# Final stage: Fourier gate rows loaded early on semaphores of their own, and the last group's weight and gated-row splits reordered

A Trainium2 kernel in raw Bass, reviewed for correctness before it was run.

## The reference

~~~python
import jax, jax.numpy as jnp
from jax import lax
import numpy as np
D_MODEL = 1024
BATCH = 1
SEQ = 2048
DEPTH = 1
CTX_LEN = 256
GRID_W = 64
EXPAND = 2
MIX_WIDTH = EXPAND * D_MODEL
HGRN_WIDTH = MIX_WIDTH // 2
FOURIER_WIDTH = MIX_WIDTH - HGRN_WIDTH
HGRN_HEAD_DIM = 128
HGRN_HEADS = HGRN_WIDTH // HGRN_HEAD_DIM
FOURIER_GROUPS = 4
FOURIER_GROUP_DIM = FOURIER_WIDTH // FOURIER_GROUPS
IN_WIDTH = 5 * HGRN_WIDTH + 2 * FOURIER_WIDTH
CHUNK = 32
POS_BASE = 10000.0
EPS = 1e-6
F_MIN = 1e-6
kernel_name = "hybrid_hgrn2_fnet_prefix"
F32 = jnp.float32
def rmsnorm(x, w):
    xf = x.astype(F32)
    y = xf * lax.rsqrt(jnp.mean(xf * xf, axis=-1, keepdims=True) + EPS)
    return (y * w.astype(F32)).astype(x.dtype)
def sincos_2d(length, dim):
    rows = length // GRID_W
    row = jnp.repeat(jnp.arange(rows, dtype=F32), GRID_W)
    col = jnp.tile(jnp.arange(GRID_W, dtype=F32), rows)
    quarter = dim // 4
    omega = jnp.power(POS_BASE, -jnp.arange(quarter, dtype=F32) / quarter)
    def axis_code(p):
        ang = p[:, None] * omega[None, :]
        return jnp.concatenate([jnp.sin(ang), jnp.cos(ang)], axis=-1)
    return jnp.concatenate([axis_code(row), axis_code(col)], axis=-1)
def to_heads(t):
    return t.reshape(t.shape[:-1] + (HGRN_HEADS, HGRN_HEAD_DIM))
def split_proj(p):
    a = HGRN_WIDTH
    return jnp.split(p, [a, 2 * a, 3 * a, 4 * a, 5 * a, 5 * a + FOURIER_WIDTH], axis=-1)
def layer_lower_bounds(lower_bounds):
    p = jax.nn.softmax(lower_bounds.astype(F32), axis=1)
    return jnp.cumsum(p, axis=1) - p[:, :1]
def forget_gate(z, lb):
    z = z.astype(F32)
    lb = lb.reshape(HGRN_HEADS, HGRN_HEAD_DIM)
    k = (1.0 - lb) * jax.nn.sigmoid(-z)
    log_f = jnp.log(jnp.maximum(1.0 - k, F_MIN))
    return k, log_f
def chunk_scan(q, k, v, log_f, s0):
    b_, length, h, _ = q.shape
    dv = v.shape[-1]
    n = length // CHUNK
    def blocks(t):
        return t.reshape(b_, n, CHUNK, h, t.shape[-1]).transpose(1, 0, 3, 2, 4)
    tri = jnp.tril(jnp.ones((CHUNK, CHUNK), dtype=bool))[:, :, None]
    def step(state, inp):
        qc, kc, vc, gc = inp
        bcum = jnp.cumsum(gc, axis=2)
        o_inter = jnp.einsum("bhtd,bhde->bhte", qc * jnp.exp(bcum), state)
        rel = jnp.where(tri, bcum[:, :, :, None, :] - bcum[:, :, None, :, :], 0.0)
        decay = jnp.where(tri, jnp.exp(rel), 0.0)
        scores = jnp.einsum("bhtd,bhsd,bhtsd->bhts", qc, kc, decay)
        o_intra = jnp.einsum("bhts,bhse->bhte", scores, vc)
        b_end = bcum[:, :, -1:, :]
        state = state * jnp.exp(b_end)[:, :, 0, :, None] + jnp.einsum(
            "bhsd,bhse->bhde", kc * jnp.exp(b_end - bcum), vc)
        return state, o_inter + o_intra
    s_final, o = lax.scan(step, s0, (blocks(q), blocks(k), blocks(v), blocks(log_f)))
    return o.transpose(1, 0, 3, 2, 4).reshape(b_, length, h, dv), s_final
def final_state(k, v, log_f):
    bcum = jnp.cumsum(log_f, axis=1)
    w = k * jnp.exp(bcum[:, -1:] - bcum)
    return jnp.einsum("bthd,bthe->bhde", w, v)
def fourier_mix(u, w_four, b_four):
    b_, length, _ = u.shape
    ug = u.astype(F32).reshape(b_, length, FOURIER_GROUPS, FOURIER_GROUP_DIM)
    spec = jnp.fft.fftn(ug, axes=(1, 3), norm="ortho").real
    y = jnp.einsum("blgc,gcd->blgd", spec, w_four.astype(F32)).reshape(b_, length, FOURIER_WIDTH)
    return (y + b_four.astype(F32)).astype(u.dtype)
def mix_stream(h, w_in, lb_f, lb_b, s0_f, s0_b, hn_w, w_four, b_four, w_out):
    p = h @ w_in
    i_in, z_f, z_b, q_in, gate_a, u_f, gate_f = split_proj(p)
    v = to_heads(i_in).astype(F32)
    q = jax.nn.silu(to_heads(q_in).astype(F32))
    k_f, g_f = forget_gate(to_heads(z_f), lb_f)
    k_b, g_b = forget_gate(to_heads(z_b), lb_b)
    o_f, s_f = chunk_scan(q, k_f, v, g_f, s0_f)
    flip = lambda t: jnp.flip(t, axis=1)
    o_b, s_b = chunk_scan(flip(q), flip(k_b), flip(v), flip(g_b), s0_b)
    o = o_f + flip(o_b)
    o = o * lax.rsqrt(jnp.mean(o * o, axis=-1, keepdims=True) + EPS)
    o = o * hn_w.astype(F32).reshape(HGRN_HEADS, HGRN_HEAD_DIM)
    y_a = o.reshape(h.shape[:-1] + (HGRN_WIDTH,)).astype(h.dtype) * jax.nn.silu(gate_a)
    y_f = fourier_mix(u_f, w_four, b_four) * jax.nn.silu(gate_f)
    out = jnp.concatenate([y_a, y_f], axis=-1) @ w_out
    return out, s_f, s_b
def context_final_states(h, w_in, lb_f, lb_b):
    p = h @ w_in[:, :3 * HGRN_WIDTH]
    i_in, z_f, z_b = jnp.split(p, [HGRN_WIDTH, 2 * HGRN_WIDTH], axis=-1)
    v = to_heads(i_in).astype(F32)
    k_f, g_f = forget_gate(to_heads(z_f), lb_f)
    k_b, g_b = forget_gate(to_heads(z_b), lb_b)
    flip = lambda t: jnp.flip(t, axis=1)
    return final_state(k_f, v, g_f), final_state(flip(k_b), flip(v), flip(g_b))
def setup_inputs(seed: int = 0) -> dict:
    key = jax.random.key(seed)
    ks = jax.random.split(key, 14)
    d = D_MODEL
    nrm = lambda k, s: jax.random.normal(k, s, dtype=F32)
    return {
        "x": nrm(ks[0], (BATCH, SEQ, d)),
        "c": nrm(ks[1], (BATCH, d)),
        "ctx": nrm(ks[2], (BATCH, CTX_LEN, d)),
        "c_ctx": nrm(ks[3], (d,)),
        "norm_w": 1.0 + 0.02 * nrm(ks[4], (DEPTH, d)),
        "w_ada": 0.5 * d ** -0.5 * nrm(ks[5], (DEPTH, d, 3 * d)),
        "b_ada": 0.01 * nrm(ks[6], (DEPTH, 3 * d)),
        "w_in": d ** -0.5 * nrm(ks[7], (DEPTH, d, IN_WIDTH)),
        "lower_bounds": 1.0 + 0.1 * nrm(ks[8], (2, DEPTH, HGRN_WIDTH)),
        "hgrn_norm_w": 1.0 + 0.02 * nrm(ks[9], (DEPTH, HGRN_WIDTH)),
        "w_fourier": FOURIER_GROUP_DIM ** -0.5 * nrm(ks[10], (DEPTH, FOURIER_GROUPS, FOURIER_GROUP_DIM, FOURIER_GROUP_DIM)),
        "b_fourier": 0.01 * nrm(ks[11], (DEPTH, FOURIER_WIDTH)),
        "w_out": MIX_WIDTH ** -0.5 * nrm(ks[12], (DEPTH, MIX_WIDTH, d)),
        "final_norm_w": 1.0 + 0.02 * nrm(ks[13], (d,)),
    }
def reference(x, c, ctx, c_ctx, norm_w, w_ada, b_ada, w_in, lower_bounds, hgrn_norm_w,
              w_fourier, b_fourier, w_out, final_norm_w):
    b_, length, d = x.shape
    x = x + sincos_2d(length, d).astype(x.dtype)[None]
    lbs = layer_lower_bounds(lower_bounds)
    sc = jax.nn.silu(c)
    scc = jax.nn.silu(c_ctx)
    zero = jnp.zeros((b_, HGRN_HEADS, HGRN_HEAD_DIM, HGRN_HEAD_DIM), dtype=F32)
    for l in range(DEPTH):
        shift, scale, gate = jnp.split(sc @ w_ada[l] + b_ada[l], 3, axis=-1)
        shift_c, scale_c, gate_c = jnp.split(scc @ w_ada[l] + b_ada[l], 3, axis=-1)
        hc = rmsnorm(ctx, norm_w[l]) * (1.0 + scale_c) + shift_c
        if l < DEPTH - 1:
            out_c, s_f, s_b = mix_stream(hc, w_in[l], lbs[0, l], lbs[1, l], zero, zero,
                                         hgrn_norm_w[l], w_fourier[l], b_fourier[l], w_out[l])
        else:
            s_f, s_b = context_final_states(hc, w_in[l], lbs[0, l], lbs[1, l])
        hx = rmsnorm(x, norm_w[l]) * (1.0 + scale[:, None]) + shift[:, None]
        out_x, _, _ = mix_stream(hx, w_in[l], lbs[0, l], lbs[1, l], s_f, s_b,
                                 hgrn_norm_w[l], w_fourier[l], b_fourier[l], w_out[l])
        x = x + gate[:, None] * out_x
        if l < DEPTH - 1:
            ctx = ctx + gate_c * out_c
    return rmsnorm(x, final_norm_w)
_drawn_inputs = setup_inputs
def setup_inputs(seed=0):
    import zlib
    import numpy as np
    out = dict(_drawn_inputs(seed))
    spreads = {}
    factors = {'ctx': 51.148,
     'c_ctx': 64.0,
     'norm_w': 8.0,
     'b_ada': 8.0,
     'hgrn_norm_w': 27.864,
     'b_fourier': 51.017,
     'final_norm_w': 7.815}
    for name, (base, spread) in spreads.items():
        noise = np.random.default_rng([zlib.crc32(name.encode()), seed]).standard_normal(out[name].shape)
        drawn = base * np.exp(spread * noise) if base else spread * noise
        out[name] = __import__('jax').numpy.asarray(drawn.astype(out[name].dtype))
    for name, factor in factors.items():
        out[name] = (out[name] * factor).astype(out[name].dtype)
    return out
~~~

## The kernel before

This version passed the check below.

Parts that the change does not touch are left out, as marked.

~~~python
from contextlib import ExitStack
from dataclasses import dataclass
import concourse.bass as bass
import numpy as np
from concourse import mybir
from concourse.alu_op_type import AluOpType as ALU
F32 = mybir.dt.float32
F32R = mybir.dt.float32r
U8 = mybir.dt.uint8
ACT = mybir.ActivationFunctionType
AX = mybir.AxisListType
P = 128
D = 1024
SEQ = 2048
CTX = 256
GRID_W = 64
KT = D // P
HEADS = 8
HG = HEADS * P
FG = 4
FC = 256
FW = FG * FC
MIX = HG + FW
NT = SEQ // P
GRP = 512
NG = SEQ // GRP
TPG = GRP // P
EPS = 1e-6
F_MIN = 1e-6
COL_I, COL_ZF, COL_ZB, COL_Q, COL_GA, COL_U, COL_GF = (HG * 0, HG, 2 * HG, 3 * HG, 4 * HG, 5 * HG, 5 * HG + FW)
DMA = 16
# ... lines 32 to 46 left out
class Room:
# ... lines 48 to 58 left out
    def sb(self, name, shape, dt=F32):
        return self.stack.enter_context(self.nc.sbuf_tensor(f"{self.stage}_{name}", shape, dt))
# ... lines 61 to 65 left out
    def ps(self, name, shape=(P, GRP), dt=F32):
        return self.stack.enter_context(self.nc.psum_tensor(f"{self.stage}_{name}", list(shape), dt))
    def sem(self, name):
        s = self.stack.enter_context(self.nc.semaphore(f"{self.stage}_{name}"))
        self.sems.append(s)
        return s
PIECES = {
# ... lines 73 to 78 left out
OF_NEXT = ("query", "key_f", "key_b")
OF_THIS = ("gate_f", "gate_a")
W = 256
H_GROUP = KT * GRP * 4
N_BLOCKS = HG // W
KB = 1024
WORK = 78 * KB
HALF_LINE = 64
# ... lines 87 to 106 left out
def front(nc, block, r, work, spare, bank, x_rows, ctx_rows, w_ada, w_in, conds, b_ada, b_ada_cols, norm_w_cols, bounds_cols, row_codes, col_code, masks_in,
          ident, masks, one_minus_lb, h_base, h_hi, h_lo, states, value_rows, tokens, waves_even, waves_odd, waves_mid, middle, middle_col, pair_stored, mid_here, pieces, gate_row):
    H = D // 2
    CT = CTX // P
    NB = N_BLOCKS
    HC = KT * CTX * 4
    VALUE_BLOCK = (0, 1, 5, 14)
    BLOCK_V3, BLOCK_F, BLOCK_Q = 6, 12, 13
    HOME = (0, 1, 0, 0, 0, 0, 1, 1, 1, 1, 1, 1, 0, 1, 0)
    def block_c(h):
        return 2 + h if h < 3 else 4 + h
    EVENS, ODDS = 3, 2
    EVEN_N, ODD_N = (HALF + 2) // EVENS, HALF // ODDS
    E_STEPS, STEPS = EVENS * KT, (EVENS + ODDS) * KT
    FILLS = [*((0, f) for f in range(KT + 1)), (1, KT), *((1, f) for f in range(KT)), (2, KT), (2, 0), (3, KT), *((2, f) for f in range(1, KT))]
    WAVE_FILL = len(FILLS)
    FIRST_FILL = WAVE_FILL + (EVENS + ODDS) * FG
    UNITS = 3 * NG
    LAST_FILL = FIRST_FILL + UNITS
    WAVE_STORE = 3 * KT
    FIRST_STORE = WAVE_STORE + (EVENS + ODDS) * FG
    LAST_STORE = FIRST_STORE + UNITS
    WAVE_BANKS = (0, 1, 2, 3, 5, 6, 7)
# ... lines 130 to 135 left out
    T_FILLS = NG * KT
    E_ALL = T_FILLS + KT
    TILES = NT + CT
# ... lines 139 to 146 left out
    TMP = 3
# ... lines 148 to 224 left out
    PAIRS = 2 * KT
    def by_parity(dst, src):
        return ((dst[:, 0:GRP].rearrange("p (two m) -> p two m", two=2), src[:, 0:GRP].rearrange("p (m two) -> p two m", two=2)),
                (dst[:, GRP:HALF], src[:, GRP:HALF]))
# ... lines 229 to 277 left out
    def _(sp):
# ... lines 279 to 288 left out
        def load_block(at, p):
            wait_count(sp, lo_done, p)
            sp.dma_start(raw[:], w_view[:, :, at:at + W]).then_inc(w_here, DMA)
        def load_forget(h, p):
            wait_count(sp, lo_done, p)
            for d, c in enumerate((COL_ZF, COL_ZB)):
                sp.dma_start(raw[:, :, d * P:(d + 1) * P], w_view[:, :, c + h * P:c + (h + 1) * P]).then_inc(w_here, DMA)
        def load_wave_weights(k):
            if k >= 4:
# ... lines 298 to 361 left out
        sp.wait_ge(lo_done, BLOCK_Q)
        sp.dma_start(raw[:, :, 0:P], w_view[:, :, COL_Q:COL_Q + P]).then_inc(w_here, DMA)
        load_block(COL_I + 3 * W, VALUE_BLOCK[3])
    @block.vector
    def _(v):
# ... lines 367 to 392 left out
        def split_block(p, landed, size=W):
            b = HOME[p]
            v.wait_ge(w_here, landed * DMA)
            nc.vector.tensor_copy(hi[b][:, :, 0:size], raw[:, :, 0:size]).then_inc(hi_done, 1)
            v.wait_ge(hi_done, p + 1)
# ... lines 398 to 417 left out
        def pair_tokens(i):
# ... lines 419 to 424 left out
            nc.vector.tensor_tensor(there[:, 0:GRP], h_hi[3 - g][:, k, :].bitcast(F32), h_lo[3 - g][:, k, :].bitcast(F32),
                                    ALU.add).then_inc(summed, 1)
            v.wait_ge(summed, i + 1)
            if i == 0:
                v.wait_ge(row_set, 1)
            nc.vector.tensor_tensor(both[b][:], here[b][:], there[:, GRP:0:-1], ALU.add)
            nc.vector.tensor_tensor(here[b][:], here[b][:], there[:, GRP:0:-1], ALU.subtract).then_inc(paired, 1)
        def fold_wave_weights(k):
# ... lines 433 to 441 left out
            nc.vector.tensor_tensor(w_odd[k][:, :, 1:P], left, right, ALU.subtract)
            nc.vector.tensor_tensor(w_fold[k][:, :, 1:P], left, right, ALU.add).then_inc(w_folded, 1)
        def wave_weights_low(k):
            v.wait_ge(w_high_done, k + 1)
# ... lines 446 to 450 left out
        def mid_rows_low():
            v.wait_ge(mid_high_done, 4)
            low, high = (by_parity(mid_st[at:at + FG, :], mid_rows) for at in (2 * MID_AT, 0))
            for (dst, src), (rounded, _) in zip(low, high):
                nc.vector.tensor_tensor(dst, src, rounded.bitcast(F32), ALU.subtract).then_inc(mid_ready, 1)
        def tokens_low(s):
            odd, j, k = step_of(s)
# ... lines 458 to 573 left out
    def _(act):
# ... lines 575 to 632 left out
        def mid_rows_high():
            act.wait_ge(mid_cleared, 1)
            for i in range(2):
                for dst, src in by_parity(mid_st[i * MID_AT:i * MID_AT + FG, :], mid_rows):
                    nc.scalar.activation(dst, src, ACT.Copy).then_inc(mid_high_done, 1)
        def evacuate_middle(j):
            wait_step(act, KT * j + KT - 1)
# ... lines 640 to 780 left out
    def _(pe):
        def turn_rows(g, first=0, end=KT):
            for k in range(first, end):
                e = g * KT + k
# ... lines 785 to 990 left out
BASE = 8
MID = BASE // 2
LEVELS = (BASE, 16, 32, 64)
MASKED = 3
# ... lines 995 to 1020 left out
def heads(nc, block, r, front_room, work, spare, bank, handed, w_in, one_minus_lb, ident, masks, h_hi, h_lo, states, value_rows, scratch, o_rows):
    PROD, OPS, GATED, CHAIN, TOT = 8, 6, 7, 5, 5
    KEYS_T, INC, OUT = 6, 7, 8
    BANK_OF = (1, 2, 2, 2)
    PARTS = [slice(at, at + 32) for at in range(0, P, 32)]
    PIECE_SLOT = (0, 1, 0, 1, 0)
    PIECES_OF = [[(name, h + 1) for name in OF_NEXT] + [(name, h) for name in OF_THIS] for h in range(HEADS - 2)]
    PIECES_OF += [[(name, HEADS - 1) for name in OF_NEXT] + [("gate_f", HEADS - 2)],
                  [("gate_a", HEADS - 2)] + [(name, HEADS - 1) for name in OF_THIS]]
    EIGHT = (0, 1, 2, 3, 5, 7, 8, 9)
    SLOTS_OF = [[tuple(range(10))] * NG] * (HEADS - 2) + [[EIGHT] * NG, [EIGHT] * (NG - 1) + [()]]
    FIRST_PIECE = [sum(map(len, PIECES_OF[:h])) for h in range(HEADS + 1)]
    NAMED = {(h, g): (17, 16, 6, 5)[g] if h < HEADS - 2 else (32, 32, 22, 22)[g] if h == HEADS - 2 else (32, 32, 30, 0)[g]
             for h in range(HEADS) for g in range(NG)}
    FIRST_UNIT = [NG * n for n in FIRST_PIECE]
    RAW = work
    HC, VALUES, QUERY_W, GATE_W, OUT_ROWS, LITTLE = (work + HALF_LINE + i * KB for i in (60, 44, 28, 8, 24, 76))
# ... lines 1038 to 1048 left out
    PLANES_AT = (RAW, spare + 3 * row)
# ... lines 1050 to 1091 left out
    LOADS = 2
# ... lines 1093 to 1165 left out
    def _(pool):
        def turn(h, first=0):
            for j, (name, head) in list(enumerate(PIECES_OF[h]))[first:]:
                wait_count(pool, lo_done, FIRST_PIECE[h] + j)
                pool.dma_start(raw[:], w_view[:, :, bass.ds(PIECES[name][0] + head * P, P)]).then_inc(w_here, DMA)
        pool.wait_ge(handed.product, handed.wave_fills)
        name, head = PIECES_OF[0][0]
        pool.dma_start(raw[:], w_view[:, :, bass.ds(PIECES[name][0] + head * P, P)]).then_inc(w_here, DMA)
        pool.wait_ge(handed.product, handed.first_fills)
        for d in range(2):
# ... lines 1176 to 1192 left out
    def _(sp):
# ... lines 1194 to 1229 left out
        def turn(h, last):
            if h:
                start_state(h)
            for g in range(NG):
# ... lines 1234 to 1237 left out
                else:
                    for b in range(2):
                        wait_count(sp, proj_stored[b], (FIRST_UNIT[h] // 2 + 6) * DMA)
                    load(h + 1, 0, after=NG * h + g)
        first_loads()
# ... lines 1243 to 1246 left out
    def _(pe):
        named = {(h, g): NAMED.get((h, g), 0) for h in range(HEADS) for g in range(NG)}
        def project_half(h, g, slot):
# ... lines 1250 to 1262 left out
            for k in range(half * KT // 2, (half + 1) * KT // 2):
                out, w_hi, w_lo = ps_proj[unit % 2][:], hi[b][:, k, :], lo[b][:, k, :]
                tokens_hi, tokens_lo = h_hi[group][:, k, :], h_lo[group][:, k, :]
                if named[h, g] > 0:
                    named[h, g] -= 1
                    pe.wait_ge(w_here, (FIRST_PIECE[h] + j + 1) * DMA)
                    pe.wait_ge(hi_done, FIRST_PIECE[h] + j + 1)
                    nc.tensor.matmul(out, w_hi, tokens_hi, start=k == 0, stop=False)
                    pe.wait_ge(w_here, (FIRST_PIECE[h] + j + 1) * DMA)
                    pe.wait_ge(hi_done, FIRST_PIECE[h] + j + 1)
                    nc.tensor.matmul(out, w_hi, tokens_lo, start=False, stop=False)
# ... lines 1274 to 1359 left out
    def _(act):
        def split_high(h, j):
            act.wait_ge(w_here, (FIRST_PIECE[h] + j + 1) * DMA)
            free = freed_units(h, j)
            wait_count(act, proj_done, free)
# ... lines 1365 to 1369 left out
        def evacuate(h, g, slot):
# ... lines 1371 to 1376 left out
            wait_count(act, proj_done, FIRST_UNIT[h] + unit + 1)
            wait_count(act, proj_stored[unit % 2], (FIRST_UNIT[h] // 2 + unit // 2) * DMA)
            nc.scalar.activation(projected[unit % 2][:], ps_proj[unit % 2][:], PIECES[name][1],
                                 scale=PIECES[name][2]).then_inc(proj_copied, 1)
            wait_count(act, proj_copied, FIRST_UNIT[h] + unit + 1)
            act.dma_start(scratch[name][bass.ds(head * P, P), group * GRP:(group + 1) * GRP],
                          projected[unit % 2][:]).then_inc(proj_stored[unit % 2], DMA)
            if group == 0 and j + 1 < len(PIECES_OF[h]):
                split_high(h, j + 1)
# ... lines 1386 to 1412 left out
    def _(v):
# ... lines 1414 to 1435 left out
        def copy_scores(d, g, c, bank):
            into = near[d] if c == 0 and g >= NG // 2 else score[group_of(d, g)]
            dst, mask, src = into[:], masks[:, d, c:c + 1, :], ps[d][bank][:]
            if c == 1:
                dst, mask, src = (meeting(ap, d, BASE) for ap in (dst, mask, src))
            nc.vector.copy_predicated(dst, mask.to_broadcast(list(dst.shape)), src).then_inc(copied[d], 1)
        def prepare(h, g, part):
            n, b = NG * h + g, g % 2
# ... lines 1444 to 1580 left out
        def turn(h, last):
            for g in range(NG):
                step(h, g, last)
        v.wait_ge(w_here, DMA)
        nc.vector.tensor_copy(hi[0][:], raw[:]).then_inc(hi_done, 1)
        split_low(0, 0)
# ... lines 1587 to 1599 left out
HALF, QUART = SEQ // 2, SEQ // 4
TAIL_ROOM = 207 * KB + 256
SPARE = 12 * KB
MID_AT = 32
MID_K = 2 * MID_AT + FG
QT = QUART // P
# ... lines 1606 to 1626 left out
def tail(nc, block, r, heads_room, base, spare, bank, left, ident, tables_in, chan_in, sign_cols_in, sign_row_in, w_fourier, b_cols_in, waves_even, waves_odd, middle, middle_col, gate_f, gate_a, y_f,
         x_rows, row_codes, col_code, w_out, o_rows, gate_row, hgrn_cols_in, final_norm_w, out_rows):
    CC = FC // P
    H = D // 2
    F_FIRST = 6
    FOLD, SMALL_W, TAB = 0, 64 * KB + HALF_LINE, 80 * KB + 2 * HALF_LINE
    PARTS, ROWS, LITTLE = 144 * KB + 2 * HALF_LINE, 176 * KB + 3 * HALF_LINE, 204 * KB + 3 * HALF_LINE
    TAB_PLACE = (0, 2, 1, 3)
    def at(name, shape, offset, dt=F32):
        return r.at(name, shape, base + offset, dt)
    TIMES = QT // 2
# ... lines 1638 to 1670 left out
    F_SETS = (SMALL_W, SMALL_W + 8 * KB, ROWS)
    f_hi = [at(f"f_hi{i}", [P, KT, P], F_SETS[i], F32R) for i in range(3)]
    f_raw, f_lo = ([at(f"{n}{i}", [P, KT, P], F_SETS[i] + 4 * KB, dt) for i in range(3)] for n, dt in (("f_raw", F32), ("f_lo", F32R)))
    f_gate = [r.at(f"f_gate{i}", [P, KT, P], spare + i * 4 * KB) for i in range(3)]
    o = [[at(f"o{d}{b}", [P, D], PARTS + (8 * b + 4 * d) * KB) for b in range(2)] for d in range(2)]
    ga = [at(f"ga{b}", [P, HEADS, P], PARTS + (16 + 4 * b) * KB) for b in range(2)]
    A_PLACE = (PARTS + 24 * KB, F_SETS[1])
# ... lines 1678 to 1695 left out
    chan_here, small_here = sems("chan_here", "small_here")
    u_here = [r.sem(f"u_here{b}") for b in range(2)]
    mid_w_cleared, mid_cleared, mid_here = sems("mid_w_cleared", "mid_cleared", "mid_here")
    w_four_here = r.sem("w_four_here")
    table_here = [r.sem(f"table_here{a}") for a in range(4)]
    stored = [r.sem(f"stored{c}") for c in range(CC)]
    half_done = r.sem("half_done")
    once_done, fold_done, fold_hi_done, fold_lo_done, set_once = sems("once_done", "fold_done", "fold_hi_done", "fold_lo_done", "set_once")
    table_hi_done, table_lo_done, signs_ready = sems("table_hi_done", "table_lo_done", "signs_ready")
    cw_done, cw_copied, cw_hi_done, cw_lo_done, mid_done, mid_hi_done, mid_lo_done = sems(
        "cw_done", "cw_copied", "cw_hi_done", "cw_lo_done", "mid_done", "mid_hi_done", "mid_lo_done")
    p_done, p_hi_done, p_lo_done = sems("p_done", "p_hi_done", "p_lo_done")
    y_done, sine_copied, odd_mixed, combined, top_done, top_copied = sems("y_done", "sine_copied", "odd_mixed", "combined", "top_done", "top_copied")
    w_here = [r.sem(f"w_here{k}") for k in range(2 * KT)]
    w_hi_done, w_lo_done = sems("w_hi_done", "w_lo_done")
    f_here = [r.sem(f"f_here{i}") for i in range(3)]
    f_gated, f_hi_done, f_lo_done, f_used = sems("f_gated", "f_hi_done", "f_lo_done", "f_used")
    o_here, x_here, out_stored = ([r.sem(f"{n}{b}") for b in range(2)] for n in ("o_here", "x_here", "out_stored"))
    rows_here, hn_here, eps_set = sems("rows_here", "hn_here", "eps_set")
    summed, squared, reduced, rooted, inverted, scaled, gated, turned, a_hi_done, a_lo_done, a_used = sems(
        "summed", "squared", "reduced", "rooted", "inverted", "scaled", "gated", "turned", "a_hi_done", "a_lo_done", "a_used")
    coded, products_used, residual, row_squared, row_rooted, row_inverted, finished = sems(
        "coded", "products_used", "residual", "row_squared", "row_rooted", "row_inverted", "finished")
    mean_ready = r.sem("mean_ready")
    LATE = (left.w_here, *w_here, *f_here, f_gated, f_hi_done, f_lo_done, f_used, *o_here, *x_here, *out_stored, summed, squared, reduced, rooted, inverted, scaled,
            gated, turned, a_hi_done, a_lo_done, a_used, coded, products_used, residual, row_squared, row_rooted, row_inverted,
            finished, mean_ready)
    small = ((raw_sign, sign_cols_in), (raw_sign_row, sign_row_in[:, 0:2]), (b_cols, b_cols_in))
    w_view = w_out[0].rearrange("(k p) n -> k p n", p=P)
    W_ORDER = [*range(KT, 2 * KT), 0, 1, 4, 5, 2, 3, 6, 7]
    A_ORDER = (0, 2, 1, 3)
    TABLE_AT = (0, QT, QT // 2, QT + QT // 2)
    EIGHTH = QUART // 2
    M_LAST = 2 * FG - 1
    by_head = lambda ap: ap.rearrange("p (h n) -> p h n", h=HEADS)
    def array(ap, a):
        return ap[:, a * QUART:(a + 1) * QUART]
    def in_order(ap, a):
        return ap.rearrange("p (two m) -> p two m", two=2) if a % 2 else ap
    def of_time(ap, a):
        return ap.rearrange("p (m two) -> p two m", two=2) if a % 2 else ap
    def a_set(t):
        return 1 if t == NT - 1 else 0
    def y_turn(m, a):
        return 4 * m + A_ORDER.index(a) + 1
    F_SPLITS = [*((t, 0, F_FIRST) for t in range(3)), *((t, F_FIRST, KT) for t in range(3)), *((t, 0, KT) for t in range(3, NT))]
    def f_set(t):
        return t if t < 3 else (t - 3) % 2
    def f_split(t, first_k):
        return F_SPLITS.index((t, first_k, F_FIRST if first_k == 0 and t < 3 else KT)) + 1
    def f_landed(n):
        t = F_SPLITS[n][0]
        return sum(f_set(s) == f_set(t) for s, _, _ in F_SPLITS[:n + 1]) * 2 * DMA
    @block.gpsimd
    def _(pool):
        for d in range(2):
            pool.wait_ge(left.product[d], left.all_products)
        pool.memset(eps[:], EPS).then_inc(eps_set, 1)
        def load_w(k):
            pool.dma_start(w_raw[k][:], w_view[k]).then_inc(w_here[k], DMA)
        pool.wait_ge(fold_lo_done, 4 * FG)
        load_w(KT)
        load_w(KT + 1)
        pool.wait_ge(mid_done, FG)
        load_w(KT + 2)
        load_w(KT + 3)
        pool.wait_ge(p_done, 8 * FG)
        for k in range(KT + 4, 2 * KT):
            load_w(k)
        for a in A_ORDER:
            pool.wait_ge(y_done, y_turn(M_LAST, a))
            load_w(2 * a)
            load_w(2 * a + 1)
        pool.wait_ge(out_stored[1], 2 * DMA)
        r.clear(pool, but=LATE)
        heads_room.clear(pool, but=LATE)
    @block.sync
    def _(sp):
        def load_u(n):
            group = slice(n * P, (n + 1) * P)
            sp.dma_start(u[0][n % 2][:], waves_even[group, 0:HALF + 1]).then_inc(u_here[n % 2], DMA)
            sp.dma_start(u[1][n % 2][:, 0:HALF], waves_odd[group, :]).then_inc(u_here[n % 2], DMA)
        def load_w(n):
            sp.dma_start(w[:], w_fourier[n * FC:(n + 1) * FC, :].rearrange("(c p) d -> p c d", p=P)).then_inc(w_four_here, DMA)
        def store_y(n, c):
            at, m = n * FC + c * P, 2 * n + c
            sp.wait_ge(combined, 2 * m + 2)
            sp.wait_ge(top_copied, m + 1)
            sp.dma_start(y_f[at:at + P, :], y[c][:]).then_inc(stored[c], DMA)
        def load_table(a):
            sp.dma_start(tab_raw[a][:], tables_in[:, TABLE_AT[a]:TABLE_AT[a] + TIMES]).then_inc(table_here[a], DMA)
        def load_f(n):
            t, first, end = F_SPLITS[n]
            s = f_set(t)
            for dst, src in ((f_raw[s], y_f), (f_gate[s], gate_f)):
                sp.dma_start(dst[:, first:end, :], src[first * P:end * P, t * P:(t + 1) * P].rearrange("(k p) t -> p k t", p=P)
                             ).then_inc(f_here[s], DMA)
        def load_o(t):
            tok, b = slice(t * P, (t + 1) * P), t % 2
            for d in range(2):
                sp.dma_start(o[d][b][:], o_rows[d][tok, :]).then_inc(o_here[b], DMA)
            sp.dma_start(ga[b][:], gate_a[:, tok].rearrange("(h p) t -> p h t", p=P)).then_inc(o_here[b], DMA)
        def load_x(t):
            tok, b = slice(t * P, (t + 1) * P), t % 2
            sp.dma_start(x[b][:], x_rows[tok, :]).then_inc(x_here[b], DMA)
            wait_count(sp, coded, t)
            sp.dma_start(row[:], row_codes[tok, :]).then_inc(x_here[b], DMA)
        sp.wait_ge(left.proj_done, left.all_units)
        load_w(0)
        sp.dma_start(chan_all[:], chan_in).then_inc(chan_here, DMA)
        load_u(0)
        sp.wait_ge(mid_cleared, 1)
# ... lines 1808 to 1812 left out
        load_table(2)
        load_table(1)
        for d in range(2):
            sp.wait_ge(left.product[d], left.all_products)
        for dst, src in small:
            sp.dma_start(dst[:], src).then_inc(small_here, DMA)
        load_table(3)
        load_u(1)
        for n in range(FG):
            if n < FG - 1:
                if n + 2 < FG:
                    sp.wait_ge(fold_lo_done, 4 * (n + 1))
                    load_u(n + 2)
                sp.wait_ge(cw_done, 2 * n + 2)
                load_w(n + 1)
            else:
                sp.wait_ge(p_done, 8 * FG)
                for sem in left.proj_stored:
                    sp.wait_ge(sem, left.all_units // 2 * DMA)
                for c in range(CC):
                    sp.wait_ge(stored[c], (FG - 1) * DMA)
                load_f(0)
                load_f(1)
            for c in range(CC):
                store_y(n, c)
        sp.wait_ge(top_done, 2 * FG)
        for d in range(2):
            sp.wait_ge(left.o_stored[d], left.steps * DMA)
        sp.wait_ge(stored[0], FG * DMA)
        load_f(2)
        load_o(0)
        for c in range(CC):
            sp.wait_ge(stored[c], FG * DMA)
        for n in range(3, 6):
            sp.wait_ge(f_hi_done, n - 2)
            load_f(n)
        load_o(1)
        sp.dma_start(res_gate[:], row_on_all(gate_row[0, :], D)).then_inc(rows_here, DMA)
        sp.dma_start(fnw[:], row_on_all(final_norm_w, D)).then_inc(rows_here, DMA)
        for half in range(P // GRID_W):
            sp.dma_start(col[half * GRID_W:(half + 1) * GRID_W, :], col_code).then_inc(rows_here, DMA)
        sp.wait_ge(f_used, 1)
        load_f(6)
        sp.wait_ge(gated, 1)
        load_o(2)
        sp.wait_ge(f_used, 3)
        load_x(0)
        for t in range(1, NT):
            if t + 3 < NT:
                sp.wait_ge(f_used, t + 2 if t > 1 else 2)
                load_f(t + 6)
            if t + 2 < NT:
                sp.wait_ge(gated, t + 1)
                load_o(t + 2)
            if t >= 2:
                sp.wait_ge(out_stored[t % 2], (t // 2) * DMA)
            load_x(t)
    @block.vector
    def _(v):
        def fold_again(n, a):
            src, op = u[a // 2][n % 2], (ALU.add, ALU.subtract, ALU.subtract, ALU.add)[a]
            out = array(fold, a)
            if a == 0:
                v.wait_ge(u_here[n % 2], (n // 2 + 1) * 2 * DMA)
                half = halves[0][:, 0:QUART + 1]
                nc.vector.tensor_tensor(half[:, 0:QUART], src[:, 0:QUART], src[:, HALF:QUART:-1], op)
                nc.vector.tensor_copy(half[:, QUART:QUART + 1], src[:, QUART:QUART + 1]).then_inc(half_done, 1)
                v.wait_ge(half_done, 2 * n + 1)
                nc.vector.tensor_tensor(out[:, 0:EIGHTH], half[:, 0:EIGHTH], half[:, QUART:EIGHTH:-1], ALU.add)
# ... lines 1882 to 1885 left out
            if a == 2:
                half = halves[1][:, 0:QUART + 1]
                nc.vector.tensor_tensor(half, src[:, 0:QUART + 1], src[:, HALF:QUART - 1:-1], op).then_inc(half_done, 1)
                v.wait_ge(half_done, 2 * n + 2)
                nc.vector.tensor_tensor(out[:, 0:EIGHTH], half[:, 0:EIGHTH], half[:, QUART:EIGHTH:-1], ALU.subtract)
# ... lines 1891 to 1893 left out
                return
            nc.vector.tensor_tensor(out, src[:, 0:QUART], src[:, HALF:QUART:-1], op).then_inc(fold_done, 1)
            if a == 3:
                v.wait_ge(fold_done, 5 * n + 4)
                nc.vector.tensor_copy(out[:, 0:1], src[:, QUART:QUART + 1]).then_inc(fold_done, 1)
        def split_fold_low(n, a):
            v.wait_ge(fold_hi_done, 4 * n + a + 1)
# ... lines 1901 to 1920 left out
        def combine(n, c, odd):
# ... lines 1922 to 1937 left out
            else:
# ... lines 1939 to 1941 left out
                nc.vector.scalar_tensor_tensor(out[:, SEQ - 2:HALF:-4], cos[:, EIGHTH:], bias, sin[:, EIGHTH:], ALU.add, ALU.add)
                nc.vector.scalar_tensor_tensor(out[:, SEQ - 4:HALF:-4], cos[:, 1:EIGHTH], bias, sin[:, 1:EIGHTH], ALU.add,
                                               ALU.add).then_inc(combined, 1)
        def split_w_low(j):
            k = W_ORDER[j]
            v.wait_ge(w_hi_done, j + 1)
            if k >= KT:
                nc.vector.tensor_tensor(w_lo[k][:], w_raw[k][:], w_hi[k][:].bitcast(F32), ALU.subtract).then_inc(w_lo_done, 1)
            else:
                nc.vector.scalar_tensor_tensor(w_lo[k][:], w_raw[k][:], hn[:, k:k + 1], w_hi[k][:].bitcast(F32),
                                               ALU.mult, ALU.subtract).then_inc(w_lo_done, 1)
        def gate_f_part(n):
            t, first, end = F_SPLITS[n]
            s = f_set(t)
            v.wait_ge(f_here[s], f_landed(n))
            nc.vector.tensor_tensor(f_raw[s][:, first:end, :], f_raw[s][:, first:end, :], f_gate[s][:, first:end, :], ALU.mult).then_inc(f_gated, 1)
        def split_f_low(n):
            t, first, end = F_SPLITS[n]
            s = f_set(t)
            v.wait_ge(f_hi_done, n + 1)
            nc.vector.tensor_tensor(f_lo[s][:, first:end, :], f_raw[s][:, first:end, :], f_hi[s][:, first:end, :].bitcast(F32),
                                    ALU.subtract).then_inc(f_lo_done, 1)
        def add_directions(t):
            b = t % 2
            v.wait_ge(o_here[b], (t // 2 + 1) * 3 * DMA)
            nc.vector.tensor_tensor(o[0][b][:], o[0][b][:], o[1][b][:], ALU.add).then_inc(summed, 1)
        def reduce_squares(t):
            v.wait_ge(squared, t + 1)
            wait_count(v, inverted, t)
            nc.vector.tensor_reduce(stat[:, 0, :], by_head(work[:]), AX.X, ALU.add).then_inc(reduced, 1)
        def scale_heads(t):
            oo = o[0][t % 2]
            v.wait_ge(rooted, t + 1)
            nc.vector.reciprocal(stat[:, 2, :], stat[:, 1, :]).then_inc(inverted, 1)
            v.wait_ge(inverted, t + 1)
            inv = stat[:, 2, :].rearrange("p (h o) -> p h o", o=1).to_broadcast([P, HEADS, P])
            nc.vector.tensor_tensor(by_head(oo[:]), by_head(oo[:]), inv, ALU.mult).then_inc(scaled, 1)
        def gate_heads(t):
            v.wait_ge(turned, t + 1)
# ... lines 1981 to 1990 left out
        def add_codes(t):
            b = t % 2
            v.wait_ge(x_here[b], (t // 2 + 1) * 2 * DMA)
            nc.vector.tensor_tensor(x[b][:, 0:H], x[b][:, 0:H], row[:], ALU.add)
            nc.vector.tensor_tensor(x[b][:, H:D], x[b][:, H:D], col[:], ALU.add).then_inc(coded, 1)
# ... lines 1996 to 2026 left out
        def finish(t):
# ... lines 2028 to 2031 left out
            nc.vector.scalar_tensor_tensor(x[b][:], x[b][:], fin[:, 2:3], fnw[:], ALU.mult, ALU.mult).then_inc(finished, 1)
        v.wait_ge(left.proj_done, left.all_units)
        nc.vector.memset(mid_st[:].bitcast(F32), 0.0).then_inc(mid_cleared, 1)
        for b in range(2):
            nc.vector.memset(u[1][b][:, HALF:HALF + 1], 0.0).then_inc(set_once, 1)
        nc.vector.memset(mid_w[:].bitcast(F32), 0.0).then_inc(mid_w_cleared, 1)
        left.chain(v, HEADS - 1, NG - 1)
        v.wait_ge(set_once, 2)
        fold_again(0, 0)
# ... lines 2041 to 2049 left out
        for n in range(FG):
            last = n == FG - 1
            split_middle_low(n)
            if last:
                split_w_low(0)
                split_w_low(1)
            for f in range(8):
                split_p_low(n, f)
                if n == 0 and f % 2:
                    split_table_low(f // 2)
            if not last:
                for a in range(4):
                    fold_again(n + 1, a)
            else:
                split_w_low(2)
                split_w_low(3)
            v.wait_ge(small_here, len(small) * DMA)
            combine(n, 0, 0)
            if last:
                split_w_low(4)
                split_w_low(5)
            combine(n, 0, 1)
            if not last:
                for a in range(4):
                    split_fold_low(n + 1, a)
                for i in range(2):
                    split_cw_low(n + 1, i)
            else:
                split_w_low(6)
                split_w_low(7)
                gate_f_part(0)
                gate_f_part(1)
            combine(n, 1, 0)
            if last:
                split_f_low(0)
                split_f_low(1)
            combine(n, 1, 1)
        v.wait_ge(hn_here, DMA)
        split_w_low(8)
        gate_f_part(2)
        split_w_low(9)
        split_f_low(2)
        add_directions(0)
        split_w_low(10)
        reduce_squares(0)
        split_w_low(11)
        for n in range(3, 6):
            gate_f_part(n)
        scale_heads(0)
        for n in range(3, 6):
            split_f_low(n)
        for j in range(12, 16):
            split_w_low(j)
        gate_heads(0)
        split_heads_low(0)
# ... lines 2105 to 2135 left out
    def _(act):
# ... lines 2137 to 2168 left out
        def copy_top(n, c):
# ... lines 2170 to 2172 left out
            nc.scalar.activation(y[c][:, HALF:HALF + 1], ps_top[:, 0:1], ACT.Identity, bias=b_cols[:, m:m + 1]).then_inc(top_copied, 1)
        def split_w_high(j):
            k = W_ORDER[j]
            act.wait_ge(w_here[k], DMA)
            if k >= KT:
                nc.scalar.activation(w_hi[k][:], w_raw[k][:], ACT.Copy).then_inc(w_hi_done, 1)
            else:
                nc.scalar.activation(w_hi[k][:], w_raw[k][:], ACT.Copy, scale=hn[:, k:k + 1]).then_inc(w_hi_done, 1)
        def split_f_high(n):
            t, first, end = F_SPLITS[n]
            s = f_set(t)
            act.wait_ge(f_gated, n + 1)
            nc.scalar.activation(f_hi[s][:, first:end, :], f_raw[s][:, first:end, :], ACT.Copy).then_inc(f_hi_done, 1)
        def square(t):
            act.wait_ge(summed, t + 1)
            wait_count(act, reduced, t)
            nc.scalar.activation(work[:], o[0][t % 2][:], ACT.Square).then_inc(squared, 1)
        def root(t):
            act.wait_ge(reduced, t + 1)
            nc.scalar.activation(stat[:, 1, :], stat[:, 0, :], ACT.Sqrt, scale=1.0 / P, bias=eps[:, 0:1]).then_inc(rooted, 1)
        def split_heads_high(t):
            act.wait_ge(gated, t + 1)
# ... lines 2195 to 2208 left out
        def store_last(j):
            b, cols = (NT - 1) % 2, slice(j * H, (j + 1) * H)
            act.wait_ge(finished, NT + j)
            act.dma_start(out_rows[(NT - 1) * P:NT * P, cols], x[b][:, cols]).then_inc(out_stored[b], DMA)
        def store(t):
            act.wait_ge(finished, t + 1)
            act.dma_start(out_rows[t * P:(t + 1) * P, :], x[t % 2][:]).then_inc(out_stored[t % 2], DMA)
        act.wait_ge(left.proj_done, left.all_units)
        split_cw_high(0, 0)
        split_fold_high(0, 0)
        split_cw_high(0, 1)
        left.rows_out(act, HEADS - 1, NG - 1)
        split_fold_high(0, 1)
        act.dma_start(hn[:], hgrn_cols_in).then_inc(hn_here, DMA)
# ... lines 2223 to 2227 left out
        for n in range(FG):
# ... lines 2229 to 2232 left out
            if last:
                split_w_high(0)
                split_w_high(1)
            for f in range(8):
                if n == 0 and f == 2:
                    for sem in left.proj_stored:
                        act.wait_ge(sem, left.all_units // 2 * DMA)
                if n == 0 and f == 4:
                    for d in range(2):
                        act.wait_ge(left.o_stored[d], left.steps * DMA)
                split_p_high(n, f)
                if n == 0 and f % 2:
                    split_table_high(f // 2)
            if last:
                split_w_high(2)
                split_w_high(3)
            copy_sine(n, 0, 0)
            if last:
                split_w_high(4)
                split_w_high(5)
            copy_sine(n, 0, 1)
            copy_top(n, 0)
            if not last:
                for a in range(4):
                    split_fold_high(n + 1, a)
                for i in range(2):
                    split_cw_high(n + 1, i)
            else:
                split_w_high(6)
                split_w_high(7)
            copy_sine(n, 1, 0)
            if last:
                split_f_high(0)
                split_f_high(1)
            copy_sine(n, 1, 1)
            copy_top(n, 1)
        act.wait_ge(eps_set, 1)
        act.wait_ge(hn_here, DMA)
        split_w_high(8)
        split_w_high(9)
        split_f_high(2)
        split_w_high(10)
        square(0)
        split_w_high(11)
        root(0)
        for n in range(3, 6):
            split_f_high(n)
        for j in range(12, 16):
            split_w_high(j)
        split_heads_high(0)
        square(1)
        root(1)
        split_f_high(6)
        square(2)
        root(2)
        for t in range(NT):
            if t + 1 < NT:
                if t and t + 3 < NT:
                    split_f_high(t + 6)
                split_heads_high(t + 1)
            if t == NT - 1:
# ... lines 2294 to 2304 left out
        for b in range(2):
            act.wait_ge(out_stored[b], (NT // 2 + b) * DMA)
    @block.tensor
    def _(pe):
# ... lines 2309 to 2351 left out
        def waves(n, c):
# ... lines 2353 to 2381 left out
            nc.tensor.matmul(ps_top[:, 0:2], mid_lo[0:1, ch], ones, start=False, stop=True).then_inc(top_done, 1)
        def f_part(t, first, end):
            s = f_set(t)
            pe.wait_ge(f_lo_done, f_split(t, first))
            if first == 0 and t >= 3:
                pe.wait_ge(products_used, t - 2)
# ... lines 2388 to 2394 left out
            if end == KT:
                last.then_inc(f_used, 1)
        def a_part(t, half):
            pe.wait_ge(a_lo_done, t + 1)
# ... lines 2399 to 2418 left out
        def turn_heads(t):
            pe.wait_ge(scaled, t + 1)
            wait_count(pe, gated, t)
            for k in range(KT):
                last = nc.tensor.transpose(ps_t[k // 4][:, k % 4, :], o[0][t % 2][:, k * P:(k + 1) * P], ident[:])
            last.then_inc(turned, 1)
        for d in range(2):
            pe.wait_ge(left.key_t_copied[d], left.steps)
        pe.wait_ge(chan_here, DMA)
        channel_weights(0)
        left.outputs(pe, HEADS - 1, NG - 1)
        for n in range(FG):
            middle(n)
            if n == 0:
                pe.wait_ge(left.proj_copied, left.all_units)
            channels(n)
            if n == 0:
                for d in range(2):
                    pe.wait_ge(left.o_copied[d], left.steps)
                pe.wait_ge(small_here, len(small) * DMA)
                pe.wait_ge(signs_ready, 2)
# ... lines 2440 to 2464 left out
def program(nc, x, ctx, w_ada, b_ada, w_in, w_fourier, w_out, final_norm_w, conds, b_ada_cols, norm_w_cols, bounds_cols,
            hgrn_cols, b_fourier_cols, row_codes, col_code, masks_in, tables, chan_tables, sign_cols, sign_row, out):
    def scratch(name, shape):
        return nc.dram_tensor(name, shape, F32).ap()
# ... lines 2469 to 2517 left out
AS_GIVEN = ["x", "ctx", "w_ada", "b_ada", "w_in", "w_fourier", "w_out", "final_norm_w"]
def kernel(**inputs):
# ... lines 2520 to 2536 left out
    for name, a in given.items():
        a = np.ascontiguousarray(a)
        arrays[f"in_{name}"] = a
        args.append(nc.dram_tensor(f"in_{name}", a.shape, mybir.dt.from_np(a.dtype), kind="ExternalInput").ap())
    args.append(nc.dram_tensor("out", (1, SEQ, D), F32, kind="ExternalOutput").ap())
# ... lines 2542 to 2544 left out
~~~

## The change

The Fourier gate rows of the first three token tiles come from a scratch tensor that the previous stage has already finished, so they need not wait for the Fourier result. The change gives the gate loads their own semaphores and issues the first three whole tiles during the second Fourier group; later tiles still load rows and gate together. In the last group it brings the high split of the first two gated row tiles forward and moves three output-weight splits later, so that the vector and scalar engines have the first output products ready sooner.

~~~diff
--- before.py
+++ after.py
@@ -1707,18 +1707,18 @@
     p_done, p_hi_done, p_lo_done = sems("p_done", "p_hi_done", "p_lo_done")
     y_done, sine_copied, odd_mixed, combined, top_done, top_copied = sems("y_done", "sine_copied", "odd_mixed", "combined", "top_done", "top_copied")
     w_here = [r.sem(f"w_here{k}") for k in range(2 * KT)]
     w_hi_done, w_lo_done = sems("w_hi_done", "w_lo_done")
-    f_here = [r.sem(f"f_here{i}") for i in range(3)]
+    f_here, f_gate_here = ([r.sem(f"{n}{i}") for i in range(3)] for n in ("f_here", "f_gate_here"))
     f_gated, f_hi_done, f_lo_done, f_used = sems("f_gated", "f_hi_done", "f_lo_done", "f_used")
     o_here, x_here, out_stored = ([r.sem(f"{n}{b}") for b in range(2)] for n in ("o_here", "x_here", "out_stored"))
     rows_here, hn_here, eps_set = sems("rows_here", "hn_here", "eps_set")
     summed, squared, reduced, rooted, inverted, scaled, gated, turned, a_hi_done, a_lo_done, a_used = sems(
         "summed", "squared", "reduced", "rooted", "inverted", "scaled", "gated", "turned", "a_hi_done", "a_lo_done", "a_used")
     coded, products_used, residual, row_squared, row_rooted, row_inverted, finished = sems(
         "coded", "products_used", "residual", "row_squared", "row_rooted", "row_inverted", "finished")
     mean_ready = r.sem("mean_ready")
-    LATE = (left.w_here, *w_here, *f_here, f_gated, f_hi_done, f_lo_done, f_used, *o_here, *x_here, *out_stored, summed, squared, reduced, rooted, inverted, scaled,
+    LATE = (left.w_here, *w_here, *f_here, *f_gate_here, f_gated, f_hi_done, f_lo_done, f_used, *o_here, *x_here, *out_stored, summed, squared, reduced, rooted, inverted, scaled,
             gated, turned, a_hi_done, a_lo_done, a_used, coded, products_used, residual, row_squared, row_rooted, row_inverted,
             finished, mean_ready)
     small = ((raw_sign, sign_cols_in), (raw_sign_row, sign_row_in[:, 0:2]), (b_cols, b_cols_in))
     w_view = w_out[0].rearrange("(k p) n -> k p n", p=P)
@@ -1744,9 +1744,12 @@
     def f_split(t, first_k):
         return F_SPLITS.index((t, first_k, F_FIRST if first_k == 0 and t < 3 else KT)) + 1
     def f_landed(n):
         t = F_SPLITS[n][0]
-        return sum(f_set(s) == f_set(t) for s, _, _ in F_SPLITS[:n + 1]) * 2 * DMA
+        return sum(f_set(s) == f_set(t) for s, _, _ in F_SPLITS[:n + 1]) * DMA
+    def gate_landed(n):
+        t = F_SPLITS[n][0]
+        return (1 + sum(s >= 3 and f_set(s) == f_set(t) for s, _, _ in F_SPLITS[:n + 1])) * DMA
     @block.gpsimd
     def _(pool):
         for d in range(2):
             pool.wait_ge(left.product[d], left.all_products)
@@ -1783,14 +1786,18 @@
             sp.wait_ge(top_copied, m + 1)
             sp.dma_start(y_f[at:at + P, :], y[c][:]).then_inc(stored[c], DMA)
         def load_table(a):
             sp.dma_start(tab_raw[a][:], tables_in[:, TABLE_AT[a]:TABLE_AT[a] + TIMES]).then_inc(table_here[a], DMA)
+        def load_f_gate(t):
+            s = f_set(t)
+            sp.dma_start(f_gate[s][:], gate_f[:, t * P:(t + 1) * P].rearrange("(k p) t -> p k t", p=P)).then_inc(f_gate_here[s], DMA)
         def load_f(n):
             t, first, end = F_SPLITS[n]
             s = f_set(t)
-            for dst, src in ((f_raw[s], y_f), (f_gate[s], gate_f)):
-                sp.dma_start(dst[:, first:end, :], src[first * P:end * P, t * P:(t + 1) * P].rearrange("(k p) t -> p k t", p=P)
-                             ).then_inc(f_here[s], DMA)
+            sp.dma_start(f_raw[s][:, first:end, :], y_f[first * P:end * P, t * P:(t + 1) * P].rearrange("(k p) t -> p k t", p=P)
+                         ).then_inc(f_here[s], DMA)
+            if t >= 3:
+                load_f_gate(t)
         def load_o(t):
             tok, b = slice(t * P, (t + 1) * P), t % 2
             for d in range(2):
                 sp.dma_start(o[d][b][:], o_rows[d][tok, :]).then_inc(o_here[b], DMA)
@@ -1824,12 +1831,15 @@
                     sp.wait_ge(fold_lo_done, 4 * (n + 1))
                     load_u(n + 2)
                 sp.wait_ge(cw_done, 2 * n + 2)
                 load_w(n + 1)
+                if n == 1:
+                    for sem in left.proj_stored:
+                        sp.wait_ge(sem, left.all_units // 2 * DMA)
+                    for t in range(3):
+                        load_f_gate(t)
             else:
                 sp.wait_ge(p_done, 8 * FG)
-                for sem in left.proj_stored:
-                    sp.wait_ge(sem, left.all_units // 2 * DMA)
                 for c in range(CC):
                     sp.wait_ge(stored[c], (FG - 1) * DMA)
                 load_f(0)
                 load_f(1)
@@ -1953,8 +1963,9 @@
         def gate_f_part(n):
             t, first, end = F_SPLITS[n]
             s = f_set(t)
             v.wait_ge(f_here[s], f_landed(n))
+            v.wait_ge(f_gate_here[s], gate_landed(n))
             nc.vector.tensor_tensor(f_raw[s][:, first:end, :], f_raw[s][:, first:end, :], f_gate[s][:, first:end, :], ALU.mult).then_inc(f_gated, 1)
         def split_f_low(n):
             t, first, end = F_SPLITS[n]
             s = f_set(t)
@@ -2066,25 +2077,26 @@
             v.wait_ge(small_here, len(small) * DMA)
             combine(n, 0, 0)
             if last:
                 split_w_low(4)
-                split_w_low(5)
             combine(n, 0, 1)
             if not last:
                 for a in range(4):
                     split_fold_low(n + 1, a)
                 for i in range(2):
                     split_cw_low(n + 1, i)
             else:
-                split_w_low(6)
-                split_w_low(7)
                 gate_f_part(0)
                 gate_f_part(1)
+                split_w_low(5)
             combine(n, 1, 0)
             if last:
                 split_f_low(0)
                 split_f_low(1)
+                split_w_low(6)
             combine(n, 1, 1)
+            if last:
+                split_w_low(7)
         v.wait_ge(hn_here, DMA)
         split_w_low(8)
         gate_f_part(2)
         split_w_low(9)
@@ -2248,25 +2260,26 @@
                 split_w_high(3)
             copy_sine(n, 0, 0)
             if last:
                 split_w_high(4)
-                split_w_high(5)
             copy_sine(n, 0, 1)
             copy_top(n, 0)
             if not last:
                 for a in range(4):
                     split_fold_high(n + 1, a)
                 for i in range(2):
                     split_cw_high(n + 1, i)
             else:
-                split_w_high(6)
-                split_w_high(7)
+                split_w_high(5)
+                split_f_high(0)
+                split_f_high(1)
             copy_sine(n, 1, 0)
             if last:
-                split_f_high(0)
-                split_f_high(1)
+                split_w_high(6)
             copy_sine(n, 1, 1)
             copy_top(n, 1)
+            if last:
+                split_w_high(7)
         act.wait_ge(eps_set, 1)
         act.wait_ge(hn_here, DMA)
         split_w_high(8)
         split_w_high(9)
~~~

## The check

The check is the build for the chip, then a run in the instruction-level simulator with its race detector on. The run must end, and the outputs must be finite and agree with the reference within bounds. The ways it can end:

A. it passes
B. a data race: two accesses to the same memory (SBUF, PSUM or DRAM) that nothing orders, a PSUM bank conflict among them
C. a semaphore race: a wait that different increments can meet, or an increment or clear that is not ordered with a wait and can change what the wait sees
D. deadlock or hang: instructions wait on each other for ever, whether the build finds the cycle, the simulator stops, or the run times out
E. NaN or inf turns up in an output or on the way
F. wrong values: finite, but they differ from the reference by more than the check allows
G. a read of memory that was never written or still holds another tile's data, or an access out of bounds
H. the build refuses the kernel: no space, an operand or instruction that the hardware rules do not allow, or a check of the builder such as low-precision accumulation
I. the chip stops the program with an error

## The review, before the run

**`f_here` counts.** Each `load_f(n)` now adds 16 instead of 32, and `f_landed` drops its factor 2. Set 0 sees splits n=0 (16), n=3 (32), n=6 (48). `load_f(3)` waits `f_hi_done` ≥ 1, which follows the wait inside `gate_f_part(0)`, so no later increment can satisfy an earlier wait.

**`f_gate_here` counts.** One early load gives 16 in each set. `gate_landed` returns 16 for n=0..5, 32 for t=3 and t=4, and 48 for t=5. Set 0's second load sits in `load_f(6)` behind `f_used` ≥ 1. That follows `split_f_low(3)`, hence also `gate_f_part(3)`, the last reader of the old `f_gate[0]`. Set 1 is the same behind `f_used` ≥ 2, and from t=5 on the `f_used` waits are unchanged.

**DRAM source.** `gate_f` is written by the previous stage's ACT DMAs. SP still waits for both `left.proj_stored` totals before the first `load_f_gate`. The destination `[P, KT, P]` matches the 1024 × 128 slice.

**Destination in `spare`; least trusted.** The three tiles fill all 12 KB, now written in group 1 rather than from group 3 on. `heads` keeps planes there.
- SP has already passed `left.product`.
- It has also passed `fold_lo_done` ≥ 8, `cw_done` ≥ 4, and `store_y(0, 1)` with `combined` ≥ 4 and `top_copied` ≥ 2.
- Those put DVE past `left.chain`, PE past `left.outputs` and ACT past `left.rows_out`. `proj_stored` covers projection stores.
- The other visible tail buffers use `base + offset`. Buffers touched before the previous stage ends, such as `u[1][b]` and `mid_st`, cannot overlap live planes.
- A tail buffer in the omitted allocation lines that also lies in `spare` would race. Nothing shown suggests one.

**Deadlock in the last group.**
- ACT: w4, sine(0,1), top 0, w5, f0, f1, sine(1,0), w6, sine(1,1), top 1, w7.
- DVE: w4, combine(0,1), gate 0, gate 1, w5, combine(1,0), f0, f1, w6, combine(1,1), w7.
- ACT's `split_f_high(0)` and `(1)` need `f_gated` 1 and 2. DVE gives these after combine(0,1), whose sine ACT has already copied.
- `load_f(0)` needs `p_done` 32 and `stored` 48, which come from PE's channel step and groups 0..2. It does not need the blocked `copy_sine(3, 1, 0)`.
- DVE's w5, w6 and w7 each follow a reachable ACT split. Weight 13 (`W_ORDER[5]`) comes from Pool after `p_done` 32. No cycle.

**Ordering that program order used to give.** `f_lo_done` ≥ 1 used to imply eight low weight splits; now it implies six, j=0..5. The first part of tile 0 covers k < `F_FIRST` = 6, exactly those weights. The second part waits `f_lo_done` ≥ 4, after `split_w_low(7)`. So it holds even if `f_part` has no wait of its own on the weights.

ACT's f0 no longer follows `copy_sine(3, 1, 0)`. DVE's `split_f_low(0)` still follows `combine(3, 1, 0)`, which consumes that sine. PE's implied ordering against those PSUM banks is therefore kept.

**`f_hi[0]` and `f_hi[1]` written earlier.** They lie in `SMALL_W`. The f loads already landed in that area at `p_done` 32. Anything PE reads there to the end of the last `waves` would already have raced before. A buffer read only in the first half of `waves(3, 1)` is the remaining, unlikely conflict.

**Clears.** `LATE` includes `f_gate_here`. SP's `proj_stored` wait moved earlier, so it stays ahead of `heads_room.clear`.

**Resources.** Three more semaphores. The tail holds about 95 against the 256 per core that the Trainium skill's overview gives; the other stages' counts are not shown.

**Numerics.** Same operands, same operations, same splits; only order and timing change.

Chances: A 77%, B 11%, C 3%, D 3%, E 1%, F 2%, G 1%, H 2%, I 0%.

Forecast: A

## The result

The version passed the check. It also gave the right result on a Trainium2 chip.

## Which parts matter

Each of these was run through the same check:

- the change without its part at lines 1790 to 1831 (from `for dst, src in ((f_raw[s], y_f), (f_gate[s], gate_f)):`) of the kernel before: failed with a semaphore race ("SemaphoreRace: DVE (I-27135) waits for semaphore $157 tail_f_here0 >= 16, which can be met by SP (I-26582) (incremented it to 16) and also by SP (I-26583) (incremented it to 32): on hardware the wait may pass after either.")

## Why

**One load per wait value on `f_here`.** This is the place that a run decides. After the change each `load_f(n)` adds 16 to `f_here[s]`, and `f_landed` counts 16 per split.

For set 0 the first three waits are 16 (n=0), 32 (n=3) and 48 (n=6). `load_f(3)` comes after `sp.wait_ge(f_hi_done, n - 2)`, which is 1 for n=3. ACT gives that only after `f_gated` ≥ 1, so DVE has already passed its wait for 16. Sets 1 and 2 follow the same pattern with `f_hi_done` ≥ 2 and 3.

The run without the part at lines 1790 to 1831 keeps the old `load_f`, which puts the row load and the gate load both on `f_here[s]`, while DVE already waits for the halved count. The checker refused it: "waits for semaphore $157 tail_f_here0 >= 16, which can be met by SP (I-26582) (incremented it to 16) and also by SP (I-26583) (incremented it to 32)". Only `f_landed(0)` gives 16 on set 0, so the wait is the one in `gate_f_part(0)`. The product could have read rows that had not landed.

That variant also never increments `f_gate_here`, so by the code it would hang at the next wait. The race was reported first; the hang is not run.

**Gate counts.** The early load gives 16 in each set, and `gate_landed` returns 16 for n=0..5. The second load into set 0 follows `sp.wait_ge(f_used, 1)`. `f_used` rises after the `end == KT` part, which waits for `f_lo_done` ≥ 4, and DVE reaches that after `gate_f_part(3)`, the last reader of the old tile. Leaving out the `1 +` in `gate_landed` would have let t=3 use the old gate tile, unless the checker objected first (not run).

**Early source and destination.** SP still waits for both `left.proj_stored` totals before `load_f_gate`, so `gate_f` is complete.

The destination in `spare` also served the previous stage. By n=1 SP has passed `left.product` and `store_y(0, 1)`, which needs `combined` ≥ 4 and `top_copied` ≥ 2. Those lie behind DVE's `left.chain`, PE's wait on `left.o_copied`, and ACT's wait on `left.o_stored` at f == 4. Loading at the start of the stage would have lost those orderings (not run).

**Clears.** Pool clears once `out_stored[1]` reaches 32, while later tiles still load. `*f_gate_here` in `LATE` keeps those counts alive. Omitting it would have cleared semaphores still in use (not run).

**Moved weight splits.** The first f part covers k < `F_FIRST` = 6, which are weights j=0..5. DVE runs `split_w_low(5)` before `split_f_low(0)`, so `f_lo_done` ≥ 1 still implies them. The second part waits for 4, after `split_w_low(7)`. Moving j=5 behind `split_f_low(0)` would have left this depending on waits in left-out lines.

**No cycle.** On ACT, `split_f_high(0)` now stands before `copy_sine(3, 1, 0)`. On DVE, `gate_f_part(0)`, which releases it, stands after `combine(n, 0, 1)` and before `combine(n, 1, 0)`. ACT waits for DVE there. In the lines shown, what DVE needs up to that point is high splits and sines that stand earlier on ACT, the gate rows loaded at n == 1, and row loads that need `p_done` 32 and `stored` 48.

**Not settled.** Which earlier buffers share the bytes of `f_hi[0]` and `f_hi[1]`, now written sooner, and what else lies in `spare`, stand in left-out lines. For those only the pass and the chip result speak. No run separates the gain in time.

## On a chip

The simulator's pass leaves open real DMA and engine timing. Here the version also gave the right result on a Trainium2 chip; that rests on the reported run, and it does not show every possible timing.

## The review in hindsight

The forecast of a pass was right. The deciding step was the count: "`load_f(3)` waits `f_hi_done` ≥ 1, which follows the wait inside `gate_f_part(0)`, so no later increment can satisfy an earlier wait." The run with the SP part left out fails on exactly that wait, because two loads then share the semaphore while the wait counts one. The weight argument, six splits for `F_FIRST` = 6, and the walk through ACT's and DVE's new order also closed real risks.

One step is weaker than it reads. On the earlier writes of `f_hi[0]` and `f_hi[1]` it says "The f loads already landed in that area at `p_done` 32." The f loads land in `f_raw`, at `F_SETS[i] + 4 * KB`, while `f_hi` starts at `F_SETS[i]` and takes 4 KB. The bytes differ, so the earlier loads do not by themselves clear the `f_hi` bytes. The review did leave a remaining conflict open there, and the pass shows that none was found.

## What to carry to other kernels

When two loads that shared a semaphore are given one each, change the increments and the expected counts together: the run with the old loads and the halved count failed with a semaphore race. For each wait value, check that no later increment of that semaphore can satisfy the wait in place of the ones it counts. When a load moves earlier, list again what the destination held and which waits the issuing engine has already passed by then.
